# Pair-split storage for the streamed float32r matmul operands (hidden state, output projection, expert inputs and down weights), with the trailing PE probes removed

A Trainium2 kernel in raw Bass, reviewed for correctness before it was run.

## The reference

~~~python
import math
import jax
import jax.numpy as jnp
from jax import lax
import numpy as np
D_MODEL = 1024
BATCH = 1
SEQ = 512
DEPTH = 1
DEC_BATCH = 1
DEC_SEQ = 1024
PAST_LEN = 128
GRID_W = 64
N_ATTN_HEADS = 8
HEAD_DIM = 64
ATTN_WIDTH = N_ATTN_HEADS * HEAD_DIM
WIN_ROWS_MAX = 8
WIN_COLS = 16
CONV_WIDTH = D_MODEL - ATTN_WIDTH
CONV_GROUPS = 8
CONV_K = 31
IN_COLS = 3 * ATTN_WIDTH + 2 * CONV_WIDTH
N_EXPERTS = 16
EC_FACTOR = 2
D_EXPERT = 2816
N_MOD = 6
EPS = 1e-6
kernel_name = "hymba_na_conformer_ec_encoder"
def rms_norm(x, g):
    xf = x.astype(jnp.float32)
    y = xf * lax.rsqrt(jnp.mean(xf * xf, axis=-1, keepdims=True) + EPS)
    return (y * g.astype(jnp.float32)).astype(x.dtype)
def neighbourhood_attention(q, k, v, rpb):
    B, L, H, dh = q.shape
    rows = L // GRID_W
    wr = min(WIN_ROWS_MAX, rows)
    qg = q.reshape(B, rows, GRID_W, H, dh)
    kg = k.reshape(B, rows, GRID_W, H, dh)
    vg = v.reshape(B, rows, GRID_W, H, dh)
    cols = jnp.arange(GRID_W)
    col_start = jnp.clip(cols - WIN_COLS // 2, 0, GRID_W - WIN_COLS)
    col_idx = col_start[:, None] + jnp.arange(WIN_COLS)[None, :]
    col_off = col_idx - cols[:, None] + (WIN_COLS - 1)
    scale = HEAD_DIM ** -0.5
    def one_row(args):
        q_r, r = args
        rs = jnp.clip(r - wr // 2, 0, rows - wr)
        k_blk = lax.dynamic_slice_in_dim(kg, rs, wr, axis=1)
        v_blk = lax.dynamic_slice_in_dim(vg, rs, wr, axis=1)
        k_win = k_blk[:, :, col_idx]
        v_win = v_blk[:, :, col_idx]
        row_off = rs + jnp.arange(wr) - r + (WIN_ROWS_MAX - 1)
        bias = rpb[:, row_off[:, None, None], col_off[None, :, :]]
        bias = jnp.transpose(bias, (0, 2, 1, 3)).astype(jnp.float32)
        s = jnp.einsum('bqhd,brqchd->bhqrc', q_r, k_win).astype(jnp.float32) * scale + bias[None]
        p = jax.nn.softmax(s.reshape(B, H, GRID_W, wr * WIN_COLS), axis=-1)
        p = p.reshape(B, H, GRID_W, wr, WIN_COLS).astype(v.dtype)
        return jnp.einsum('bhqrc,brqchd->bqhd', p, v_win)
    out = lax.map(one_row, (jnp.transpose(qg, (1, 0, 2, 3, 4)), jnp.arange(rows)))
    return jnp.transpose(out, (1, 0, 2, 3, 4)).reshape(B, L, H * dh)
def conformer_conv(a, gt, conv_w, conv_b, conv_ln_g, conv_ln_b):
    B, L, C = a.shape
    u = a * jax.nn.sigmoid(gt)
    u = lax.conv_general_dilated(
        u, conv_w[:, None, :].astype(u.dtype), window_strides=(1,),
        padding=[(CONV_K // 2, CONV_K // 2)], dimension_numbers=('NWC', 'WIO', 'NWC'),
        feature_group_count=C) + conv_b
    uf = u.astype(jnp.float32).reshape(B, L, CONV_GROUPS, C // CONV_GROUPS)
    mu = jnp.mean(uf, axis=-1, keepdims=True)
    var = jnp.mean(jnp.square(uf - mu), axis=-1, keepdims=True)
    un = ((uf - mu) * lax.rsqrt(var + EPS)).reshape(B, L, C)
    un = (un * conv_ln_g.astype(jnp.float32) + conv_ln_b.astype(jnp.float32)).astype(a.dtype)
    return jax.nn.silu(un)
def expert_choice_ffn(h, w_router, w_gate, w_up, w_down):
    B, L, D = h.shape
    n = B * L
    cap = max(1, EC_FACTOR * n // N_EXPERTS)
    hf = h.reshape(n, D)
    aff = jax.nn.softmax((hf @ w_router).astype(jnp.float32), axis=-1)
    g, idx = lax.top_k(aff.T, cap)
    xe = hf[idx]
    hid = jax.nn.silu(jnp.einsum('ecd,edf->ecf', xe, w_gate)) * jnp.einsum('ecd,edf->ecf', xe, w_up)
    ye = jnp.einsum('ecf,efd->ecd', hid, w_down) * g[..., None].astype(h.dtype)
    y = jnp.zeros((n, D), h.dtype).at[idx.reshape(-1)].add(ye.reshape(-1, D))
    return y.reshape(B, L, D)
def encoder_layer(x, c, ada_w, ada_b, norm1_g, w_in, q_norm_g, k_norm_g, rpb,
                  conv_w, conv_b, conv_ln_g, conv_ln_b, w_out, norm2_g,
                  w_router, w_gate, w_up, w_down):
    B, L, D = x.shape
    ada = jax.nn.silu(c) @ ada_w + ada_b
    shift1, scale1, gate1, shift2, scale2, gate2 = [m[:, None, :] for m in jnp.split(ada, N_MOD, axis=-1)]
    h = rms_norm(x, norm1_g) * (1 + scale1) + shift1
    z = h @ w_in
    q, k, v, ca, cg = jnp.split(
        z, [ATTN_WIDTH, 2 * ATTN_WIDTH, 3 * ATTN_WIDTH, 3 * ATTN_WIDTH + CONV_WIDTH], axis=-1)
    q = rms_norm(q.reshape(B, L, N_ATTN_HEADS, HEAD_DIM), q_norm_g)
    k = rms_norm(k.reshape(B, L, N_ATTN_HEADS, HEAD_DIM), k_norm_g)
    v = v.reshape(B, L, N_ATTN_HEADS, HEAD_DIM)
    attn_out = neighbourhood_attention(q, k, v, rpb)
    conv_out = conformer_conv(ca, cg, conv_w, conv_b, conv_ln_g, conv_ln_b)
    mix = jnp.concatenate([attn_out, conv_out], axis=-1) @ w_out
    x = x + gate1 * mix
    h2 = rms_norm(x, norm2_g) * (1 + scale2) + shift2
    x = x + gate2 * expert_choice_ffn(h2, w_router, w_gate, w_up, w_down)
    return x
def setup_inputs(seed: int = 0) -> dict:
    key = jax.random.key(seed)
    ks = jax.random.split(key, 24)
    f32 = jnp.float32
    nrm = lambda k, shape, s: (jax.random.normal(k, shape, f32) * s).astype(f32)
    return {
        "x_prompt": nrm(ks[0], (BATCH, SEQ, D_MODEL), 1.0),
        "x_sample": nrm(ks[1], (DEC_BATCH, DEC_SEQ, D_MODEL), 1.0),
        "c_prompt": nrm(ks[2], (BATCH, D_MODEL), 1.0),
        "c_sample": nrm(ks[3], (DEC_BATCH, D_MODEL), 1.0),
        "ada_w": nrm(ks[4], (D_MODEL, N_MOD * D_MODEL), 0.5 * D_MODEL ** -0.5),
        "ada_b": nrm(ks[5], (N_MOD * D_MODEL,), 0.01),
        "norm1_g": 1.0 + nrm(ks[6], (D_MODEL,), 0.01),
        "w_in": nrm(ks[7], (D_MODEL, IN_COLS), D_MODEL ** -0.5),
        "q_norm_g": 1.0 + nrm(ks[8], (HEAD_DIM,), 0.01),
        "k_norm_g": 1.0 + nrm(ks[9], (HEAD_DIM,), 0.01),
        "rpb": nrm(ks[10], (N_ATTN_HEADS, 2 * WIN_ROWS_MAX - 1, 2 * WIN_COLS - 1), 0.1),
        "conv_w": nrm(ks[11], (CONV_K, CONV_WIDTH), CONV_K ** -0.5),
        "conv_b": nrm(ks[12], (CONV_WIDTH,), 0.01),
        "conv_ln_g": 1.0 + nrm(ks[13], (CONV_WIDTH,), 0.01),
        "conv_ln_b": nrm(ks[14], (CONV_WIDTH,), 0.01),
        "w_out": nrm(ks[15], (D_MODEL, D_MODEL), D_MODEL ** -0.5),
        "norm2_g": 1.0 + nrm(ks[16], (D_MODEL,), 0.01),
        "w_router": nrm(ks[17], (D_MODEL, N_EXPERTS), D_MODEL ** -0.5),
        "w_gate": nrm(ks[18], (N_EXPERTS, D_MODEL, D_EXPERT), D_MODEL ** -0.5),
        "w_up": nrm(ks[19], (N_EXPERTS, D_MODEL, D_EXPERT), D_MODEL ** -0.5),
        "w_down": nrm(ks[20], (N_EXPERTS, D_EXPERT, D_MODEL), D_EXPERT ** -0.5),
    }
def reference(x_prompt, x_sample, c_prompt, c_sample, ada_w, ada_b, norm1_g, w_in,
              q_norm_g, k_norm_g, rpb, conv_w, conv_b, conv_ln_g, conv_ln_b, w_out,
              norm2_g, w_router, w_gate, w_up, w_down):
    y_prompt = x_prompt
    y_sample = x_sample
    for _ in range(DEPTH):
        y_prompt = encoder_layer(y_prompt, c_prompt, ada_w, ada_b, norm1_g, w_in, q_norm_g, k_norm_g, rpb,
                                 conv_w, conv_b, conv_ln_g, conv_ln_b, w_out, norm2_g,
                                 w_router, w_gate, w_up, w_down)
        y_sample = encoder_layer(y_sample, c_sample, ada_w, ada_b, norm1_g, w_in, q_norm_g, k_norm_g, rpb,
                                 conv_w, conv_b, conv_ln_g, conv_ln_b, w_out, norm2_g,
                                 w_router, w_gate, w_up, w_down)
    return (y_prompt, y_sample)
_drawn_inputs = setup_inputs
def setup_inputs(seed=0):
    import zlib
    import numpy as np
    out = dict(_drawn_inputs(seed))
    spreads = {}
    factors = {'ada_b': 6.957,
     'norm1_g': 8.0,
     'q_norm_g': 8.0,
     'k_norm_g': 8.0,
     'rpb': 8.0,
     'conv_b': 8.0,
     'conv_ln_g': 8.0,
     'conv_ln_b': 29.766,
     'norm2_g': 8.0}
    for name, (base, spread) in spreads.items():
        noise = np.random.default_rng([zlib.crc32(name.encode()), seed]).standard_normal(out[name].shape)
        drawn = base * np.exp(spread * noise) if base else spread * noise
        out[name] = jnp.asarray(drawn.astype(out[name].dtype))
    for name, factor in factors.items():
        out[name] = (out[name] * factor).astype(out[name].dtype)
    return out
~~~

## The kernel before

This version passed the check below.

Parts that the change does not touch are left out, as marked.

~~~python
import itertools
from contextlib import ExitStack
import numpy as np
import concourse.bass as bass
from concourse import mybir
F32 = mybir.dt.float32
F32R = mybir.dt.float32r
U32 = mybir.dt.uint32
ALU = mybir.AluOpType
ACT = mybir.ActivationFunctionType
AX = mybir.AxisListType
P = 128
D = 1024
KD = D // P
PROMPT, SAMPLE = 512, 1024
TOKENS = PROMPT + SAMPLE
TILES = TOKENS // P
NCH = TOKENS // 512
MODS = 6
HEADS, DH = 8, 64
WA = HEADS * DH
WC = D - WA
IN_COLS = 3 * WA + 2 * WC
GRID_W, WIN_ROWS, WIN_COLS = 64, 8, 16
CONV_K = 31
PAD = CONV_K // 2
EXPERTS, FACTOR, FF = 16, 2, 2816
EPS = 1e-6
CAP_P = FACTOR * PROMPT // EXPERTS
CAP_S = FACTOR * SAMPLE // EXPERTS
CAP = CAP_P + CAP_S
FT = FF // P
CHUNKS = FT // 2
NEG = -1e30
Q_COLS, K_COLS = 16, 32
COL_BLOCKS = GRID_W // Q_COLS
KEY_COL0 = [min(max(Q_COLS * j - WIN_COLS // 2, 0), GRID_W - K_COLS) for j in range(COL_BLOCKS)]
ROW_SETS = [(0, 0, 0, 8, 8, 0), (PROMPT, 0, 0, 12, 16, 256), (PROMPT, 8, 4, 12, 16, 640)]
PATTERN = [0, 1, 1, 2]
BIAS_COLS = 1024
EARLY_GAP = 13216
BELOW_V, BELOW_QK, BELOW_BIAS_P = 6656, 5632, 4096
QK_GAP, ATTEND_GAP = 232, 3328
CONV_GAP = 1536
X3_GAP = 512
ML_GAP = 512
RW = 32
SMALL = 656
BELOW_VALS = 50624
BLOCKS = [(s, j) for s in range(3) for j in range(COL_BLOCKS)]
V_ROWS = [(0, 0), (0, 4), (PROMPT, 0), (PROMPT, 4), (PROMPT, 8), (PROMPT, 12)]
MIX_ORDER = list(range(PROMPT // P, TILES)) + list(range(PROMPT // P))
CHUNK_ORDER = [MIX_ORDER[4 * n] // 4 for n in range(TILES // 4)]
ROUNDS = CAP_S // 8
EARLY_ROUNDS = (CAP_S - CAP_P) // 8
TOP_OPS = 3
TOP_AT = {SAMPLE // P + 1: (0, 0, 5), TILES - 2: (1, 2, 7), TILES - 1: (1, 0, 5), TILES: (2, 0, 1)}
assert sum(sum(n) for n in TOP_AT.values()) == TOP_OPS * EARLY_ROUNDS
def group(tile):
    return 0 if tile * P < PROMPT else 1
def routed_set(tile):
    return 0 if group(tile) == 0 else 1 + (tile * P - PROMPT) // (SAMPLE // 2)
def program(nc, A, outs):
    g = ExitStack()
    sems = {}
    def sem(name):
        if name not in sems:
            sems[name] = g.enter_context(nc.semaphore(name))
        return sems[name]
    def dram(name, shape):
        return nc.dram_tensor(name, shape, F32, kind="Internal").ap()
# ... lines 72 to 82 left out
    def sb(ctx, name, shape, dt=F32):
        return ctx.enter_context(nc.sbuf_tensor(name, shape, dt))
    def ps(ctx, name, shape):
        return ctx.enter_context(nc.psum_tensor(name, shape, F32))
# ... lines 87 to 135 left out
Z_TILES = [("gate", 0), ("value", 0), ("gate", 1), ("value", 1), ("q", 0), ("k", 0), ("v", 0),
           ("gate", 2), ("value", 2), ("q", 1), ("k", 1), ("gate", 3), ("value", 3), ("v", 1), ("q", 2), ("k", 2),
           ("v", 2), ("q", 3), ("k", 3), ("v", 3)]
MOD_TURN = {3: 5, 4: 6}
MOD_COUNT = {3: 14, 4: 16}
AHEAD_MODS = 2
PAIRS_K = KD // 2
H_ORDER = ([(0, 0), (1, 0), (2, 0), (3, 0), (0, 1), (1, 1), (2, 1), (3, 1), (0, 2), (1, 2), (2, 2), (3, 2)] +
           [(k, n) for k in range(4, KD) for n in range(NCH)])
Z_COL0 = {"q": 0, "k": WA, "v": 2 * WA, "value": 3 * WA, "gate": 3 * WA + WC}
NZ = len(Z_TILES)
TAPS_STEP = 8
TAPS_PART = (3, 3, 2)
CONV_V = CONV_K - 1
CONV_DONE = [2 + (CONV_V * (j + 1) - 1) // TAPS_STEP for j in range(4)]
FIRST_TAP = {2 + CONV_V * j // TAPS_STEP: j for j in range(4)}
LN_STEP = [done + 1 for done in CONV_DONE]
# ... lines 153 to 167 left out
def front(nc, A, sem, sb, ps, ada_d, rows_of, x_d, qk_d, conv_d, v_d, vw_d,
          ident, ones64, eps_col, vecs, convp, qkg, modv, modq, a1, a2, bias_p, bias_s, qk0, v):
    WR, AR, HALF_SLOTS = 3, 4, 3
    X_LOADS = [(0, 1), (1, 1), (2, 1), (3, 1), (4, 2), (6, 2), (8, 2), (10, 2)]
    CG = 4
    GC = D // CG
    HALVES = 2 * MODS
    GATES = (2, 5)
    ROWS = PAIRS_K - AHEAD_MODS
# ... lines 177 to 197 left out
    LAST = NZ - 1
# ... lines 199 to 213 left out
    with ExitStack() as c:
# ... lines 215 to 230 left out
        UW = TOKENS + 4 * PAD
        AW = TOKENS + 2 * PAD
# ... lines 233 to 254 left out
        U_P, U_S = 0, PROMPT + 2 * PAD
        A_P, A_S = 0, PROMPT + 2 * PAD
# ... lines 257 to 260 left out
        CONSTS = 16 * (5 + CG)
        HALF_K = KD // 2
        def half_slot(i):
            return (i - PAIRS_K) % HALF_SLOTS
        def wait_half(eng, i):
            eng.wait_ge(aw_loaded[half_slot(i)], 16 * ((i - PAIRS_K) // HALF_SLOTS + 2))
        def wait_tile(eng, t):
            eng.wait_ge(x_loaded[max(i for i, (t0, n) in enumerate(X_LOADS) if t0 <= t)], 16)
        def x_turned_at(half):
            return psZ[:, 2 + 3 * half, :].rearrange("p (k q) -> p k q", q=P)
        def kept_at(half, t):
            return xhT[:, HALF_K * half:HALF_K * (half + 1), t * P:(t + 1) * P]
        def pair_turned_at(q):
            return psS[:, q % 2, 256:256 + P].rearrange("p (g r) -> p r g", r=P // CG)
        def rows_at(m):
            return psS[:, m % 2, 0:GC]
        def turned_at(m, grp):
            return psS[:, m % 2, 256:512].rearrange("p (b g r) -> p g b r", g=CG, r=P // CG)[:, :, :, grp]
        def by_k(ap):
            return ap.rearrange("p (g b) -> p g b", b=2)
        def load_w(sp, ct):
# ... lines 282 to 286 left out
        def split_hi(act, ct):
            act.wait_ge(w_loaded[ct % WR], 16 * (ct // WR + 1))
            if ct >= 2:
                act.wait_ge(z_done, ct - 1)
            act.activation(w_hi[:, ct % 2], w_raw[:, ct % WR], ACT.Copy).then_inc(w_hi_ready, 1)
        def split_lo(dve, ct):
            dve.wait_ge(w_hi_ready, ct + 1)
            dve.tensor_tensor(w_lo[:, ct % 2], w_raw[:, ct % WR], w_hi[:, ct % 2].bitcast(F32),
                              ALU.subtract).then_inc(w_lo_ready, 1)
        def chunk(n):
            return slice(n * 512, (n + 1) * 512)
        def parts(store):
            return 2 if store[1] == "conv" else 2 * COL_BLOCKS if store[1] == "v" and Z_TILES[store[2]][1] < 2 else 1
        def conv_cols(n):
            at = A_P if n == 0 else A_S + (n - 1) * 512
            return slice(at, at + 512)
        def by_block(ap):
            return ap.rearrange("p (r j c) -> p j r c", j=COL_BLOCKS, c=Q_COLS)
        with nc.Block() as block:
# ... lines 306 to 309 left out
            def _(sp):
# ... lines 311 to 317 left out
                def load_aw(i):
                    sp.wait_ge(ada_half, i - PAIRS_K + 1 if i < PAIRS_K + HALF_SLOTS else i - HALF_SLOTS + 1)
                    m, half = divmod(i, 2)
                    sp.dma_start(aw[half_slot(i)], aw_v[:, 4 * half:4 * half + 4, m * D:(m + 1) * D]).then_inc(
                        aw_loaded[half_slot(i)], 16)
                def store_gate(m, order):
# ... lines 324 to 412 left out
            def _(pe):
                done = [0]
                def fill(bank, count):
                    for _ in range(count):
                        pe.matmul(bank[:, 0:P], ident[:, :], ident[:, :], start=True, stop=True)
# ... lines 418 to 455 left out
                    pe.wait_ge(ada_row, m + 1 + ROWS)
                    for b in range(2):
                        mm = pe.transpose(psS[:, m % 2, 256 + b * P:256 + (b + 1) * P], ada_sb[:, m % 2, b * P:(b + 1) * P], ident[:, :])
                    mm.then_inc(ada_turned, 1)
                def z_part(s, n, k):
                    bank = psZ[:, 3 * (s % 2) + n, :]
                    pe.matmul(bank, w_hi[:, s % 2, k, :], h_hi[:, k, chunk(n)], start=(k == 0), stop=False)
                    pe.matmul(bank, w_hi[:, s % 2, k, :], h_lo[:, k, chunk(n)], start=False, stop=False)
                    return pe.matmul(bank, w_lo[:, s % 2, k, :], h_hi[:, k, chunk(n)], start=False, stop=(k == KD - 1))
                def side(job):
                    i = index[job]
                    if i >= 2:
                        was, wj, wn = flat[i - 2][1]
                        if was in ("var", "ss"):
                            pe.wait_ge(side_act, sum(s_act[:i - 1]))
# ... lines 471 to 582 left out
            def _(act):
                act.dma_start(vecs[:, 0:3 * KD + 1], A["norm_gains"]).then_inc(consts, 16)
                for g in range(CG):
                    act.dma_start(ada_b2[32 * g:32 * g + 32], b_v[g:g + 1].to_broadcast([32, MODS, GC])).then_inc(consts, 16)
                act.dma_start(ones64[:, :], A["ones64"]).then_inc(consts, 16)
                act.dma_start(convp[:, :, :], A["conv_pack"]).then_inc(consts, 16)
# ... lines 589 to 598 left out
                    act.activation(st[:, 1, t:t + 1], st[:, 0, t:t + 1], ACT.Ln, bias=eps_col[:, :],
                                   scale=1.0 / D).then_inc(lnx_done, 1)
                    act.wait_ge(lnx_done, t + 1)
                    act.activation(st[:, 3, t:t + 1], st[:, 1, t:t + 1], ACT.Exp, scale=-0.5).then_inc(r_done, 1)
                def keep_turned(t):
                    act.wait_ge(xT_done, 2 * t + 1)
                    act.activation(kept_at(0, t), x_turned_at(0), ACT.Copy).then_inc(xT_act, 1)
                def modulate(k, n):
                    grp, cols = min(n, 1), chunk(n)
                    act.wait_ge(mod_ready, 3 * (k // 2 + 1))
                    act.wait_ge(xT_act if k < HALF_K else xT_dve, 4 * (n + 1))
                    if (k * NCH + n) // 2 >= 4 * (n + 1):
                        act.wait_ge(xT_done, 2 * ((k * NCH + n) // 2) + 2)
# ... lines 612 to 750 left out
            def _(dve):
# ... lines 752 to 758 left out
                def pair_mods(q):
                    dve.wait_ge(ada_turned, q + 1)
                    turned, ks = pair_turned_at(q), slice(2 * q, 2 * q + 2)
                    dve.tensor_copy(modv[:, :, 0, ks], turned[:, 0:2, 0:2]).then_inc(mod_ready, 1)
                    for grp in range(2):
                        dve.scalar_tensor_tensor(out=a1[:, grp, ks], in0=turned[:, grp, 2:4], scalar=1.0, in1=vecs[:, ks],
# ... lines 765 to 797 left out
                pair_bias = ada_b2[:, 0:AHEAD_MODS, :].rearrange("p m n -> p (m n)")
                def normalise(t):
                    dve.wait_ge(r_done, t + 1)
                    dve.tensor_scalar(xt[:, t, :], xt[:, t, :], st[:, 3, t:t + 1], None, ALU.mult).then_inc(xn_ready, 1)
                def keep_turned(t):
                    dve.wait_ge(xT_done, 2 * t + 2)
                    dve.tensor_copy(kept_at(1, t), x_turned_at(1)).then_inc(xT_dve, 1)
                def low_part(k, n):
                    i, grp, cols = H_ORDER.index((k, n)) + 1, min(n, 1), chunk(n)
                    dve.wait_ge(h_hi_ready, i)
                    dve.tensor_scalar(xhT[:, k, cols], xhT[:, k, cols], a1[:, grp, k:k + 1], modv[:, grp, 0, k:k + 1],
                                      ALU.mult, ALU.add).then_inc(hm_ready, 1)
                    dve.wait_ge(hm_ready, i)
                    dve.tensor_tensor(h_lo[:, k, cols], xhT[:, k, cols], h_hi[:, k, cols].bitcast(F32),
                                      ALU.subtract).then_inc(h_lo_ready, 1)
                normalise(0)
                normalise(1)
# ... lines 815 to 922 left out
def attend(nc, A, sem, sb, ps, store_counts, qk_d, v_d, vw_d, ada_d, conv_d, ident, attn, bias_p, bias_s, qk0, v, conv, wo, mh, ml, gate1, wr, w_raw):
    NB = len(BLOCKS)
    UNITS = HEADS * NB
    PAIRS = UNITS // 2
    PR = 6
# ... lines 928 to 938 left out
    FIRST = slice(MIX_ORDER[0] * P, (MIX_ORDER[0] + 1) * P)
# ... lines 940 to 1154 left out
def mix(nc, A, sem, sb, ps, rows_of, x_d, y_d, conv_d, xhat_d, ident, eps_col, modv, a2, affT, attn,
        conv, wo, mh, ml, gate1, wr, w_raw, xt, h2, small, affP, vals, idxu):
    XR = 3
# ... lines 1158 to 1172 left out
    with ExitStack() as c:
        w_hi, w_lo = wo[:, :, 0, :], wo[:, :, 1, :]
        tg, xh = w_raw[:, XR, :], w_raw[:, XR + 1:XR + 3, :]
        RG = P // RW
# ... lines 1177 to 1179 left out
        LAST = TILES - 1
        HALVES = (slice(0, D // 2), slice(D // 2, D))
        HALF_TURNS = KD // 2
# ... lines 1183 to 1189 left out
        with nc.Block() as block:
# ... lines 1191 to 1220 left out
            def _(pe):
# ... lines 1222 to 1224 left out
                def mix_part(s, n, ks):
                    for k in ks:
                        if s == 0 and n == 0:
                            pe.wait_ge(w_lo_ready, k + 1)
                        for i, (m, w) in enumerate(((mh, w_hi), (mh, w_lo), (ml, w_hi))):
                            mm = pe.matmul(psO[:, 2 * (s % 2) + n, :], m[:, s % 2, k, :],
                                           w[:, k, n * 512:(n + 1) * 512], start=(k == 0 and i == 0),
                                           stop=(k == KD - 1 and i == 2))
                    return mm
                def turn(t):
                    pe.wait_ge(xh_ready, t + 1)
                    if t >= 1:
                        pe.wait_ge(h2_ready, t)
# ... lines 1238 to 1252 left out
                def logits(t):
                    pe.wait_ge(part_out, t + 1)
                    if t >= 1:
                        pe.wait_ge(l_exp, t)
                    pe.matmul(psL[:, 0, 0:EXPERTS], part, fold, start=True, stop=True).then_inc(logit_done, 1)
                def turn_affinities(t):
                    pe.wait_ge(aff_ready, t + 1)
# ... lines 1260 to 1462 left out
def experts(nc, A, sem, sb, ps, y_d, ada_d, xhat_d, ident, vecs, modq, affT, vals, idxu):
    RING_GU, RING_DN = 3, 3
    HS, DS = 4, 3
    AHEAD, BEHIND = 2, 2
    PARTS = 4
# ... lines 1468 to 1488 left out
    SQ = P // 32
    GROUPS = CAP // 32
    W32 = D // SQ
    SMALL_AT = (4, 6)
    HALF = KD // 2
    FIRST_TURNS = KD + HALF
    def squared_in(i):
        return i - 5 if 5 <= i < 5 + GROUPS else None
    def staged_in(i):
        return i - 11 if 11 <= i < 11 + KD else None
    with ExitStack() as c:
        raw_gu = sb(c, "raw_gu", [P, RING_GU, 2, 2, KD * P])
        raw_dn = sb(c, "raw_dn", [P, RING_DN, 2, D])
# ... lines 1502 to 1504 left out
        d_lo = sb(c, "w_dn_lo_part", [P, DS, D], F32R)
        xg = sb(c, "xg", [P, 2 * D])
        xg_s, xg_p = xg[:, 0:D], xg[:, D:2 * D]
        x32 = xg[:, 0:GROUPS * W32].rearrange("p (j d) -> p j d", d=W32)
        xst = sb(c, "xst", [P, KD, CAP])
        spread_to = xst[:, :, :].rearrange("p k t -> p (k t)")[:, 0:SQ * P].rearrange("p (j t) -> p j t", t=P)
        xe = sb(c, "xe", [P, KD, 2, CAP], F32R)
        low = sb(c, "low", [P, 2, 2, CAP])
        gu = sb(c, "gu", [P, 2, 2, CAP])
        sl = sb(c, "sl", [P, 2, CAP])
        hid = sb(c, "hid", [P, 2, CAP])
        hs = sb(c, "hs", [P, HS, 2 * CAP], F32R)
        ye = sb(c, "ye", [P, D])
# ... lines 1518 to 1531 left out
        psY = ps(c, "psY", [P, 4, 512])
        def e_at(ap, e):
            return ap[bass.ds(e, 1)]
        w_gu = A["w_gu"]
        w_dn = A["w_down"].rearrange("e (c t p) d -> e c p t d", c=CHUNKS, t=2)
        with nc.Block() as block:
            @block.sync
            def _(sp):
# ... lines 1540 to 1555 left out
                def loads(e, first):
                    for ci in range(CHUNKS):
# ... lines 1558 to 1560 left out
                        if first and ci == RING_GU - 1:
                            for grp in range(2):
                                sp.dma_start(gate2[:, grp, :], ada_d[grp:grp + 1, 5 * D:6 * D].to_broadcast([P, D])).then_inc(
                                    gate_loaded, 16)
                    load_dn(e, CHUNKS - 1, first)
# ... lines 1566 to 1569 left out
            def _(pe):
# ... lines 1571 to 1577 left out
                pe.transpose(psG[:, 0, 0:80], vals[:, :], ident[0:80, 0:80])
                pe.transpose(psG[0:CAP_P, 3, 0:EXPERTS], vals[0:EXPERTS, own], ident[0:EXPERTS, 0:EXPERTS]).then_inc(tT_done, 1)
                fill(4)
                pe.wait_ge(idx_f, 1)
# ... lines 1582 to 1586 left out
                pe.wait_ge(merged, 1)
                pe.matmul(psG[:, 2, 0:2 * EXPERTS], flip[:, :], top[:, :, 64:80], start=True, stop=True).then_inc(flipped, 1)
                fill(5)
                pe.wait_ge(merged, 6)
# ... lines 1591 to 1615 left out
                def gate_up(e, i, first, last, ahead=None):
                    a = i % 2
                    n = e * FT + i
                    if i == 0 and not first:
                        pe.wait_ge(x_lo, e + PARTS)
                    if not (first and i < 2):
                        pe.wait_ge(gu_sum, n - 1)
                    parts = PARTS if first and i == 0 else 1
                    for part, m in itertools.product(range(parts), range(2)):
                        if parts == PARTS and m == 0:
                            pe.wait_ge(x_lo, part + 1)
                        pe.wait_ge(gu_lo, 2 * n + m + 1)
                        bank = psG[:, 2 * a + m]
                        for k in range(part * KD // parts, (part + 1) * KD // parts):
                            wh, wl = (w[:, a, m, k * P:(k + 1) * P] for w in (w_hi, w_lo))
                            pe.matmul(bank[:, 0:2 * CAP], wh, xe[:, k, :, :].rearrange("p a b -> p (a b)"), start=(k == 0), stop=False,
                                      skip_group_check=True)
                            mm = pe.matmul(bank[:, 0:CAP], wl, xe[:, k, 0, :], start=False, stop=(k == KD - 1),
                                           skip_group_check=True)
                            if ahead is not None and m == 1 and k in SMALL_AT:
                                if k == SMALL_AT[0]:
                                    pe.wait_ge(dn_lo, e * FT + ahead + 1)
                                    pe.wait_ge(hid_lo, e * FT + ahead + 1)
                                small_down(ahead, SMALL_AT.index(k), False)
                    mm.then_inc(gu_done, 1)
                def small_down(i, h, last):
                    return pe.matmul(psY[0:CAP_P, 2 + h, :], hs[:, i % HS, P:CAP], d_lo[:, i % DS, h * 512:(h + 1) * 512],
                                     start=False, stop=last, skip_group_check=True)
                def down(e, i, first, ahead):
                    n = e * FT + i
                    if not ahead:
                        pe.wait_ge(dn_lo, n + 1)
                        pe.wait_ge(hid_lo, n + 1)
                    if i == 0:
                        if first:
                            pe.wait_ge(merged, 7)
                        else:
                            pe.wait_ge(y_scaled, 4 * e)
                    st, en = i == 0, i == FT - 1
                    s_hi, pp, s_lo = (hs[:, i % HS, at * P:(at + 1) * P] for at in range(3))
                    for h in range(2):
                        wh, wl = (w[:, i % DS, h * 512:(h + 1) * 512] for w in (d_hi, d_lo))
                        pe.matmul(psY[:, h, :], s_hi, wh, start=st, stop=False)
                        pe.matmul(psY[:, h, :], s_hi, wl, start=False, stop=False)
                        pe.matmul(psY[:, h, :], s_lo, wh, start=False, stop=en)
                        mm = pe.matmul(psY[:, 2 + h, :], pp, wh, start=st, stop=en, skip_group_check=True)
                        if not ahead:
                            mm = small_down(i, h, en)
# ... lines 1664 to 1670 left out
                    gate_up(e, FT - 2, first, last)
                    gate_up(e, FT - 1, first, last)
                    for i in range(FT - 2 - BEHIND, FT):
                        down(e, i, first, False)
                for e in range(EXPERTS):
                    expert(e, e == 0, e == EXPERTS - 1)
                pe.wait_ge(gu_sum, EXPERTS * FT)
                w = w_hi[:, 0, 0, :]
                x = xe[:, :, :, :].rearrange("p k a b -> p (k a b)")
                def probe(i, weights, moving):
                    pe.matmul(psG[:, i % 2, :], weights, moving, start=True, stop=True)
                for i in range(4):
                    probe(i, w[:, 0:P], x[:, 0:512])
                for i in range(4):
                    probe(i, w[:, 0:P], x[:, 8:520])
                for i in range(4):
                    probe(i, w[:, 8:P + 8], x[:, 8:520])
                for i in range(4):
                    probe(i, w[:, 0:P], x[:, 24:536])
                for i in range(4):
                    probe(i, w[:, 0:P], x[:, 0:1024].rearrange("p (a b) -> p a b", b=2)[:, :, 0])
                for i in range(4):
                    probe(i, w[:, 0:P], x[:, 0:512].rearrange("p (b a) -> p a b", b=2))
                for i in range(4):
                    probe(i, w[:, 0:P], x[:, 0:2].unsqueeze(1).to_broadcast([P, 256, 2]))
                for i in range(4):
                    pe.matmul(psG[:, 0, :], w[:, 0:P], x[:, 0:512], start=(i == 0), stop=(i == 3))
                for i in range(4):
                    pe.matmul(psG[:, i % 2, :], w[:, 0:P], x[:, 8:520], start=(i < 2), stop=(i >= 2), skip_group_check=True)
            @block.gpsimd
            def _(pool):
                def gather_first():
                    pool.wait_ge(sel_ready, 1)
                    pool.indirect_dma_start(out=xg_p[0:CAP_P, :], out_offset=None, in_=xhat_d,
                                            in_offset=bass.IndirectOffsetOnAxis(ap=isel[0:CAP_P, 0:1], axis=0)).then_inc(g_loaded_p, 16)
                    pool.wait_ge(sel_ready, 2)
                    pool.indirect_dma_start(out=xg_s[:, :], out_offset=None, in_=xhat_d,
                                            in_offset=bass.IndirectOffsetOnAxis(ap=iall[:, 0:1], axis=0)).then_inc(g_loaded_s, 16)
                x_parts = xhat_d.rearrange("t (q d) -> (t q) d", q=SQ)
                def gather_groups():
                    for j in range(GROUPS):
                        pool.indirect_dma_start(out=x32[:, j, :], out_offset=None, in_=x_parts,
                                                in_offset=bass.IndirectOffsetOnAxis(ap=inow[:, j:j + 1], axis=0)).then_inc(g_loaded_s, 16)
                def scatter(e):
                    pool.wait_ge(y_scaled, 4 * e + 2)
# ... lines 1716 to 1720 left out
                    pool.indirect_dma_start(out=y_d[0], out_offset=bass.IndirectOffsetOnAxis(ap=inow[0:CAP_P, GROUPS:GROUPS + 1], axis=0),
                                            in_=yp[0:CAP_P, :], in_offset=None, compute_op=ALU.add).then_inc(y_sent_p, 16)
                    pool.wait_ge(y_sent_s, 16 * (e + 1))
                    pool.wait_ge(y_sent_p, 16 * (e + 1))
# ... lines 1725 to 1727 left out
                pool.wait_ge(xp_rest, 2)
                pool.memset(yp[CAP_P:P, :], 0.0).then_inc(xp_rest, 1)
                pool.wait_ge(xp_rest, 3)
                pool.tensor_copy(spread_to[:, :, :].rearrange("p j (q t) -> p j q t", t=32),
                                 ident[:, :].rearrange("p (j t) -> p j t", t=32).unsqueeze(2).to_broadcast([P, SQ, SQ, 32])).then_inc(xp_rest, 1)
                pool.wait_ge(xp_rest, 4)
                gather_first()
# ... lines 1735 to 1755 left out
            def _(act):
# ... lines 1757 to 1763 left out
                def hi(e, i, m):
# ... lines 1765 to 1767 left out
                    if m == 0 and i % 2 == 0:
                        act.wait_ge(gu_loaded[s], (e * per + ci // RING_GU + 1) * 16)
                    act.activation(w_hi[:, i % 2, m], raw_gu[:, s, m, i % 2], ACT.Copy).then_inc(gu_hi, 1)
                def hi_down(e, i, first):
                    ci = i // 2
# ... lines 1773 to 1776 left out
                    back = last_user(i, DS, FT)
                    if not (first and back < 0):
                        act.wait_ge(dn_done, e * FT + back + 1)
                    act.activation(d_hi[:, i % DS], raw_dn[:, s, i % 2], ACT.Copy).then_inc(dn_hi, 1)
                def xsplit(e):
                    act.wait_ge(xs_ready, KD * (e + 1))
                    act.activation(xe[:, :, 0, :], xst[:, :, :], ACT.Copy).then_inc(x_hi, 1)
                def yhalf(e):
                    act.wait_ge(pool_steps, 3 * e + 1)
                    act.wait_ge(dn_done, (e + 1) * FT)
                    act.activation(yp[0:CAP_P, :], psY[CAP_P:P, 2:4, :].rearrange("p a b -> p (a b)"), ACT.Copy).then_inc(y_half, 1)
                def step(e, i, first, last):
                    a = i % 2
                    n = e * FT + i
                    nxt = splits(e, i, last)
                    act.wait_ge(gu_done, n + 1)
                    act.activation(low[:, a], psG[:, 2 * a:2 * a + 2, CAP:2 * CAP], ACT.Copy).then_inc(gu_low, 1)
                    if nxt and i < FT - 1:
                        hi(*nxt, 0)
                    if nxt and i == FT - 1:
                        xsplit(e + 1)
                    act.wait_ge(gu_sum, n + 1)
                    act.activation(sl[:, a, :], gu[:, a, 0, :], ACT.Silu).then_inc(silu_done, 1)
                    if nxt and i < FT - 1:
# ... lines 1801 to 1806 left out
                    act.wait_ge(hid_done, n + 1)
                    act.activation(hs[:, i % HS, 0:CAP], hid[:, a, :], ACT.Copy).then_inc(hid_hi, 1)
                    if i < FT - 1:
                        hi_down(e, i, first)
# ... lines 1811 to 1824 left out
                for ks in (slice(0, HALF), slice(HALF, KD)):
                    act.activation(ye[:, :].rearrange("p (b q i) -> p b q i", q=SQ, i=32)[:, ks], square_cols(xg_s)[:, ks],
                                   ACT.Copy).then_inc(s_sorted, 1)
                act.wait_ge(x_turned, 2 * HALF)
                for part in range(PARTS // 2):
                    for k in part_of(part):
                        m = act.activation(xst[:, k, 0:P], psG[:, 2 + k // 4, (k % 4) * P:(k % 4 + 1) * P], ACT.Identity,
                                           bias=modq[:, 1, 0, k:k + 1], scale=modq[:, 1, 1, k:k + 1])
                    m.then_inc(xs_ready, KD // 2)
                    act.wait_ge(merged, 9)
                    act.wait_ge(xs_ready, KD // 2 * (part + 1))
                    ks = slice(part_of(part)[0], part_of(part)[-1] + 1)
                    act.activation(xe[:, ks, 0, :], xst[:, ks, :], ACT.Copy).then_inc(x_hi, 1)
                for part in range(PARTS // 2, PARTS):
                    act.wait_ge(merged, 9 + part)
                    ks = slice(part_of(part)[0], part_of(part)[-1] + 1)
                    act.activation(xe[:, ks, 0, :], xst[:, ks, :], ACT.Copy).then_inc(x_hi, 1)
                for e in range(EXPERTS):
                    expert(e, e == 0, e == EXPERTS - 1)
                yhalf(EXPERTS - 1)
            @block.vector
            def _(dve):
                for n in range(TOP_OPS * EARLY_ROUNDS, TOP_OPS * ROUNDS):
                    top_op(dve, vals, idxu, affT, n, top_v, top_i, top_d)
                dve.tensor_copy(idxf[:, :], idxu[:, :]).then_inc(idx_f, 1)
                dve.wait_ge(tT_done, 2)
                dve.tensor_copy(top[:, :, :], psG[:, 0:2, 0:80]).then_inc(merged, 1)
                dve.wait_ge(merged, 1)
                dve.wait_ge(xp_rest, 3)
                dve.tensor_copy(gsel[0:CAP_P, 0:EXPERTS], psG[0:CAP_P, 3, 0:EXPERTS])
                dve.tensor_copy(isel[0:CAP_P, 0:EXPERTS], psG[0:CAP_P, 3, EXPERTS:2 * EXPERTS]).then_inc(sel_ready, 1)
                dve.tensor_copy(pidx[:, :], psG[0:CAP_P, 3, EXPERTS:2 * EXPERTS])
                first, second = top[:, :, 32:48], psG[:, 2, 0:2 * EXPERTS].rearrange("p (a e) -> p a e", a=2)
# ... lines 1858 to 1861 left out
                dve.wait_ge(merged, 2)
                dve.tensor_tensor(keep[:, 2, :], first[:, 1, :], keep[:, 1, :], ALU.subtract).then_inc(merged, 1)
                dve.wait_ge(merged, 3)
                dve.tensor_tensor(keep[:, 2, :], keep[:, 2, :], keep[:, 0, :], ALU.mult).then_inc(merged, 1)
# ... lines 1866 to 1876 left out
                def lo(e, i, m):
                    dve.wait_ge(gu_hi, 2 * (e * FT + i) + m + 1)
                    dve.tensor_tensor(w_lo[:, i % 2, m], raw_gu[:, (i // 2) % RING_GU, m, i % 2],
                                      w_hi[:, i % 2, m].bitcast(F32), ALU.subtract).then_inc(gu_lo, 1)
                def lo_down(e, i):
                    dve.wait_ge(dn_hi, e * FT + i + 1)
                    dve.tensor_tensor(d_lo[:, i % DS], raw_dn[:, (i // 2) % RING_DN, i % 2],
                                      d_hi[:, i % DS].bitcast(F32), ALU.subtract).then_inc(dn_lo, 1)
                def xsplit(e):
                    dve.wait_ge(x_hi, e + PARTS)
                    dve.tensor_tensor(xe[:, :, 1, :], xst[:, :, :], xe[:, :, 0, :].bitcast(F32), ALU.subtract).then_inc(x_lo, 1)
                def y_out(e):
                    dve.wait_ge(pool_steps, 3 * e + 1)
                    dve.tensor_copy(gnow[:, 0:1], gsel[:, bass.ds(e, 1)])
                    dve.tensor_copy(gnow[:, 1:2], gsel[:, bass.ds(e + 32, 1)]).then_inc(y_scaled, 1)
                    dve.wait_ge(y_scaled, 4 * e + 1)
                    dve.wait_ge(dn_done, (e + 1) * FT)
# ... lines 1894 to 1899 left out
                    dve.scalar_tensor_tensor(out=yp[0:CAP_P, :], in0=yp[0:CAP_P, :], scalar=gnow[0:CAP_P, 0:1],
                                             in1=gate2[0:CAP_P, 0, :], op0=ALU.mult, op1=ALU.mult).then_inc(y_scaled, 1)
                def step(e, i, first, last):
                    a = i % 2
# ... lines 1904 to 1906 left out
                    if not (first and i < 2):
                        dve.wait_ge(hid_lo, n - 1)
                    dve.tensor_tensor(gu[:, a], psG[:, 2 * a:2 * a + 2, 0:CAP], low[:, a], ALU.add).then_inc(gu_sum, 1)
                    if nxt and i < FT - 1:
                        lo(*nxt, 0)
                    if nxt and i == FT - 1:
                        xsplit(e + 1)
                    dve.wait_ge(gu_sum, n + 1)
                    dve.wait_ge(silu_done, n + 1)
                    dve.tensor_tensor(hid[:, a, :], sl[:, a, :], gu[:, a, 1, :], ALU.mult).then_inc(hid_done, 1)
# ... lines 1917 to 1921 left out
                    dve.tensor_tensor(part[:, CAP + CAP_P:2 * CAP], hid[:, a, 0:P], part[:, 0:P].bitcast(F32),
                                      ALU.subtract).then_inc(hid_lo, 1)
                    lo_down(e, i)
                    j = squared_in(i)
                    if j is not None and not last:
                        if j == 0:
                            dve.wait_ge(g_loaded_s, 16 * GROUPS * (e + 1) + 16)
                        dve.transpose(xst[:, :, 32 * j:32 * j + 32], x32[:, j, :].rearrange("p (b i) -> p b i", i=32)).then_inc(x_turned, 1)
                    if nxt and i == FT - 1:
                        lo(*nxt, 0)
# ... lines 1932 to 1944 left out
                dve.tensor_copy(yp[0:CAP_P, :].rearrange("p (b q i) -> p b q i", q=SQ, i=32),
                                square_cols(xg_p[0:CAP_P, :])).then_inc(merged, 1)
                dve.wait_ge(x_turned, 4)
                def sample_part(part):
                    for k in part_of(part):
                        m = dve.tensor_scalar(xst[:, k, 0:P], psG[:, 2 + k // 4, (k % 4) * P:(k % 4 + 1) * P],
                                              modq[:, 1, 1, k:k + 1], modq[:, 1, 0, k:k + 1], ALU.mult, ALU.add)
                    m.then_inc(merged, 1)
                def lo_part(part):
                    ks = slice(part_of(part)[0], part_of(part)[-1] + 1)
                    dve.wait_ge(x_hi, part + 1)
                    dve.tensor_tensor(xe[:, ks, 1, :], xst[:, ks, :], xe[:, ks, 0, :].bitcast(F32), ALU.subtract).then_inc(x_lo, 1)
                for k in range(KD):
                    m = dve.tensor_scalar(xst[:, k, P:CAP], psG[:, k // 4, (k % 4) * P:(k % 4) * P + CAP_P],
                                          modq[:, 0, 1, k:k + 1], modq[:, 0, 0, k:k + 1], ALU.mult, ALU.add)
                    if k % HALF == HALF - 1:
                        m.then_inc(merged, 1)
                dve.wait_ge(x_turned, 3 * HALF)
# ... lines 1963 to 1974 left out
_OUTS = [((1, PROMPT, D), "float32"), ((1, SAMPLE, D), "float32")]
# ... lines 1976 to 1984 left out
                cs = min(max(cq - WIN_COLS // 2, 0), GRID_W - WIN_COLS)
                for kr in range(rs, rs + WIN_ROWS):
                    a = (kr - r + WIN_ROWS - 1) * (2 * WIN_COLS - 1) + (cs - cq + WIN_COLS - 1)
                    b = at + (kr - kr0) * K_COLS + cs - KEY_COL0[j]
                    where[q, PATTERN[j], b:b + WIN_COLS] = np.arange(a, a + WIN_COLS)
    return np.ascontiguousarray(padded[:, where])
def lay_out(inputs):
    a = {n: np.ascontiguousarray(inputs[n]) for n in (
        "x_prompt", "x_sample", "c_prompt", "c_sample", "ada_w", "w_in", "w_out",
        "w_down")}
    wide = np.zeros((KD, P, RW), np.float32)
    wide[:, :, 0:EXPERTS] = np.asarray(inputs["w_router"]).reshape(KD, P, EXPERTS)
    a["router"] = np.ascontiguousarray(np.concatenate(
        [wide.transpose(1, 0, 2).reshape(P, KD * RW), np.tile(np.eye(RW, EXPERTS, dtype=np.float32), (P // RW, 1))], axis=1))
    sq = P // 32
    a["norm_gains"] = np.ascontiguousarray(np.concatenate(
# ... lines 2001 to 2013 left out
    a["qk_gain"] = np.stack([np.tile(np.asarray(inputs[n]), P // DH) for n in ("q_norm_g", "k_norm_g")], axis=1)
# ... lines 2015 to 2024 left out
def kernel(**inputs):
# ... lines 2026 to 2029 left out
    for name, a in lay_out(inputs).items():
        arrays[f"in_{name}"] = a
        aps[name] = nc.dram_tensor(f"in_{name}", a.shape, mybir.dt.from_np(a.dtype), kind="ExternalInput").ap()
    outs = [nc.dram_tensor(f"out_{i}", s, mybir.dt.from_np(np.dtype(d)), kind="ExternalOutput").ap()
# ... lines 2034 to 2038 left out
~~~

## The change

Each 512-column block of a streamed float32r operand (for the expert inputs, each block of 192 tokens) is stored with its even columns in one half and its odd columns in the other. The matmul reads it back through an access pattern that alternates between the halves, so PSUM still receives columns in their natural order. For `w_out` and `w_down` the host permutes the columns. For the hidden state and the expert inputs, the existing copies out of PSUM or staging write the split order. The measurement matmuls that followed the last expert are dropped.

~~~diff
--- before.py
+++ after.py
@@ -59,8 +59,10 @@
 def group(tile):
     return 0 if tile * P < PROMPT else 1
 def routed_set(tile):
     return 0 if group(tile) == 0 else 1 + (tile * P - PROMPT) // (SAMPLE // 2)
+def paired(ap):
+    return ap.rearrange("p (b a) -> p a b", b=2)
 def program(nc, A, outs):
     g = ExitStack()
     sems = {}
     def sem(name):
@@ -267,10 +269,13 @@
         def wait_tile(eng, t):
             eng.wait_ge(x_loaded[max(i for i, (t0, n) in enumerate(X_LOADS) if t0 <= t)], 16)
         def x_turned_at(half):
             return psZ[:, 2 + 3 * half, :].rearrange("p (k q) -> p k q", q=P)
+        def x_pairs_at(half):
+            return psZ[:, 2 + 3 * half, :].rearrange("p (k a b) -> p k b a", a=P // 2, b=2)
         def kept_at(half, t):
-            return xhT[:, HALF_K * half:HALF_K * (half + 1), t * P:(t + 1) * P]
+            at = xhT[:, HALF_K * half:HALF_K * (half + 1), chunk(t // 4)].rearrange("p k (b a) -> p k b a", b=2)
+            return at[:, :, :, t % 4 * (P // 2):(t % 4 + 1) * (P // 2)]
         def pair_turned_at(q):
             return psS[:, q % 2, 256:256 + P].rearrange("p (g r) -> p r g", r=P // CG)
         def rows_at(m):
             return psS[:, m % 2, 0:GC]
@@ -458,11 +463,11 @@
                         mm = pe.transpose(psS[:, m % 2, 256 + b * P:256 + (b + 1) * P], ada_sb[:, m % 2, b * P:(b + 1) * P], ident[:, :])
                     mm.then_inc(ada_turned, 1)
                 def z_part(s, n, k):
                     bank = psZ[:, 3 * (s % 2) + n, :]
-                    pe.matmul(bank, w_hi[:, s % 2, k, :], h_hi[:, k, chunk(n)], start=(k == 0), stop=False)
-                    pe.matmul(bank, w_hi[:, s % 2, k, :], h_lo[:, k, chunk(n)], start=False, stop=False)
-                    return pe.matmul(bank, w_lo[:, s % 2, k, :], h_hi[:, k, chunk(n)], start=False, stop=(k == KD - 1))
+                    pe.matmul(bank, w_hi[:, s % 2, k, :], paired(h_hi[:, k, chunk(n)]), start=(k == 0), stop=False)
+                    pe.matmul(bank, w_hi[:, s % 2, k, :], paired(h_lo[:, k, chunk(n)]), start=False, stop=False)
+                    return pe.matmul(bank, w_lo[:, s % 2, k, :], paired(h_hi[:, k, chunk(n)]), start=False, stop=(k == KD - 1))
                 def side(job):
                     i = index[job]
                     if i >= 2:
                         was, wj, wn = flat[i - 2][1]
@@ -601,9 +606,9 @@
                     act.wait_ge(lnx_done, t + 1)
                     act.activation(st[:, 3, t:t + 1], st[:, 1, t:t + 1], ACT.Exp, scale=-0.5).then_inc(r_done, 1)
                 def keep_turned(t):
                     act.wait_ge(xT_done, 2 * t + 1)
-                    act.activation(kept_at(0, t), x_turned_at(0), ACT.Copy).then_inc(xT_act, 1)
+                    act.activation(kept_at(0, t), x_pairs_at(0), ACT.Copy).then_inc(xT_act, 1)
                 def modulate(k, n):
                     grp, cols = min(n, 1), chunk(n)
                     act.wait_ge(mod_ready, 3 * (k // 2 + 1))
                     act.wait_ge(xT_act if k < HALF_K else xT_dve, 4 * (n + 1))
@@ -800,9 +805,9 @@
                     dve.wait_ge(r_done, t + 1)
                     dve.tensor_scalar(xt[:, t, :], xt[:, t, :], st[:, 3, t:t + 1], None, ALU.mult).then_inc(xn_ready, 1)
                 def keep_turned(t):
                     dve.wait_ge(xT_done, 2 * t + 2)
-                    dve.tensor_copy(kept_at(1, t), x_turned_at(1)).then_inc(xT_dve, 1)
+                    dve.tensor_copy(kept_at(1, t), x_pairs_at(1)).then_inc(xT_dve, 1)
                 def low_part(k, n):
                     i, grp, cols = H_ORDER.index((k, n)) + 1, min(n, 1), chunk(n)
                     dve.wait_ge(h_hi_ready, i)
                     dve.tensor_scalar(xhT[:, k, cols], xhT[:, k, cols], a1[:, grp, k:k + 1], modv[:, grp, 0, k:k + 1],
@@ -1227,9 +1232,9 @@
                         if s == 0 and n == 0:
                             pe.wait_ge(w_lo_ready, k + 1)
                         for i, (m, w) in enumerate(((mh, w_hi), (mh, w_lo), (ml, w_hi))):
                             mm = pe.matmul(psO[:, 2 * (s % 2) + n, :], m[:, s % 2, k, :],
-                                           w[:, k, n * 512:(n + 1) * 512], start=(k == 0 and i == 0),
+                                           paired(w[:, k, n * 512:(n + 1) * 512]), start=(k == 0 and i == 0),
                                            stop=(k == KD - 1 and i == 2))
                     return mm
                 def turn(t):
                     pe.wait_ge(xh_ready, t + 1)
@@ -1491,8 +1496,10 @@
     W32 = D // SQ
     SMALL_AT = (4, 6)
     HALF = KD // 2
     FIRST_TURNS = KD + HALF
+    def in_pairs_of(ap):
+        return ap.rearrange("p k (a b) -> p b k a", b=2)
     def squared_in(i):
         return i - 5 if 5 <= i < 5 + GROUPS else None
     def staged_in(i):
         return i - 11 if 11 <= i < 11 + KD else None
@@ -1507,9 +1514,9 @@
         xg_s, xg_p = xg[:, 0:D], xg[:, D:2 * D]
         x32 = xg[:, 0:GROUPS * W32].rearrange("p (j d) -> p j d", d=W32)
         xst = sb(c, "xst", [P, KD, CAP])
         spread_to = xst[:, :, :].rearrange("p k t -> p (k t)")[:, 0:SQ * P].rearrange("p (j t) -> p j t", t=P)
-        xe = sb(c, "xe", [P, KD, 2, CAP], F32R)
+        xe = sb(c, "xe", [P, 2, KD, 2, CAP // 2], F32R)
         low = sb(c, "low", [P, 2, 2, CAP])
         gu = sb(c, "gu", [P, 2, 2, CAP])
         sl = sb(c, "sl", [P, 2, CAP])
         hid = sb(c, "hid", [P, 2, CAP])
@@ -1627,20 +1634,20 @@
                         pe.wait_ge(gu_lo, 2 * n + m + 1)
                         bank = psG[:, 2 * a + m]
                         for k in range(part * KD // parts, (part + 1) * KD // parts):
                             wh, wl = (w[:, a, m, k * P:(k + 1) * P] for w in (w_hi, w_lo))
-                            pe.matmul(bank[:, 0:2 * CAP], wh, xe[:, k, :, :].rearrange("p a b -> p (a b)"), start=(k == 0), stop=False,
+                            pe.matmul(bank[:, 0:2 * CAP], wh, xe[:, :, k, :, :].rearrange("p b s a -> p s a b"), start=(k == 0), stop=False,
                                       skip_group_check=True)
-                            mm = pe.matmul(bank[:, 0:CAP], wl, xe[:, k, 0, :], start=False, stop=(k == KD - 1),
+                            mm = pe.matmul(bank[:, 0:CAP], wl, xe[:, :, k, 0, :].rearrange("p b a -> p a b"), start=False, stop=(k == KD - 1),
                                            skip_group_check=True)
                             if ahead is not None and m == 1 and k in SMALL_AT:
                                 if k == SMALL_AT[0]:
                                     pe.wait_ge(dn_lo, e * FT + ahead + 1)
                                     pe.wait_ge(hid_lo, e * FT + ahead + 1)
                                 small_down(ahead, SMALL_AT.index(k), False)
                     mm.then_inc(gu_done, 1)
                 def small_down(i, h, last):
-                    return pe.matmul(psY[0:CAP_P, 2 + h, :], hs[:, i % HS, P:CAP], d_lo[:, i % DS, h * 512:(h + 1) * 512],
+                    return pe.matmul(psY[0:CAP_P, 2 + h, :], hs[:, i % HS, P:CAP], paired(d_lo[:, i % DS, h * 512:(h + 1) * 512]),
                                      start=False, stop=last, skip_group_check=True)
                 def down(e, i, first, ahead):
                     n = e * FT + i
                     if not ahead:
@@ -1653,9 +1660,9 @@
                             pe.wait_ge(y_scaled, 4 * e)
                     st, en = i == 0, i == FT - 1
                     s_hi, pp, s_lo = (hs[:, i % HS, at * P:(at + 1) * P] for at in range(3))
                     for h in range(2):
-                        wh, wl = (w[:, i % DS, h * 512:(h + 1) * 512] for w in (d_hi, d_lo))
+                        wh, wl = (paired(w[:, i % DS, h * 512:(h + 1) * 512]) for w in (d_hi, d_lo))
                         pe.matmul(psY[:, h, :], s_hi, wh, start=st, stop=False)
                         pe.matmul(psY[:, h, :], s_hi, wl, start=False, stop=False)
                         pe.matmul(psY[:, h, :], s_lo, wh, start=False, stop=en)
                         mm = pe.matmul(psY[:, 2 + h, :], pp, wh, start=st, stop=en, skip_group_check=True)
@@ -1673,31 +1680,8 @@
                     for i in range(FT - 2 - BEHIND, FT):
                         down(e, i, first, False)
                 for e in range(EXPERTS):
                     expert(e, e == 0, e == EXPERTS - 1)
-                pe.wait_ge(gu_sum, EXPERTS * FT)
-                w = w_hi[:, 0, 0, :]
-                x = xe[:, :, :, :].rearrange("p k a b -> p (k a b)")
-                def probe(i, weights, moving):
-                    pe.matmul(psG[:, i % 2, :], weights, moving, start=True, stop=True)
-                for i in range(4):
-                    probe(i, w[:, 0:P], x[:, 0:512])
-                for i in range(4):
-                    probe(i, w[:, 0:P], x[:, 8:520])
-                for i in range(4):
-                    probe(i, w[:, 8:P + 8], x[:, 8:520])
-                for i in range(4):
-                    probe(i, w[:, 0:P], x[:, 24:536])
-                for i in range(4):
-                    probe(i, w[:, 0:P], x[:, 0:1024].rearrange("p (a b) -> p a b", b=2)[:, :, 0])
-                for i in range(4):
-                    probe(i, w[:, 0:P], x[:, 0:512].rearrange("p (b a) -> p a b", b=2))
-                for i in range(4):
-                    probe(i, w[:, 0:P], x[:, 0:2].unsqueeze(1).to_broadcast([P, 256, 2]))
-                for i in range(4):
-                    pe.matmul(psG[:, 0, :], w[:, 0:P], x[:, 0:512], start=(i == 0), stop=(i == 3))
-                for i in range(4):
-                    pe.matmul(psG[:, i % 2, :], w[:, 0:P], x[:, 8:520], start=(i < 2), stop=(i >= 2), skip_group_check=True)
             @block.gpsimd
             def _(pool):
                 def gather_first():
                     pool.wait_ge(sel_ready, 1)
@@ -1779,9 +1763,9 @@
                         act.wait_ge(dn_done, e * FT + back + 1)
                     act.activation(d_hi[:, i % DS], raw_dn[:, s, i % 2], ACT.Copy).then_inc(dn_hi, 1)
                 def xsplit(e):
                     act.wait_ge(xs_ready, KD * (e + 1))
-                    act.activation(xe[:, :, 0, :], xst[:, :, :], ACT.Copy).then_inc(x_hi, 1)
+                    act.activation(xe[:, :, :, 0, :], in_pairs_of(xst[:, :, :]), ACT.Copy).then_inc(x_hi, 1)
                 def yhalf(e):
                     act.wait_ge(pool_steps, 3 * e + 1)
                     act.wait_ge(dn_done, (e + 1) * FT)
                     act.activation(yp[0:CAP_P, :], psY[CAP_P:P, 2:4, :].rearrange("p a b -> p (a b)"), ACT.Copy).then_inc(y_half, 1)
@@ -1833,13 +1817,13 @@
                     m.then_inc(xs_ready, KD // 2)
                     act.wait_ge(merged, 9)
                     act.wait_ge(xs_ready, KD // 2 * (part + 1))
                     ks = slice(part_of(part)[0], part_of(part)[-1] + 1)
-                    act.activation(xe[:, ks, 0, :], xst[:, ks, :], ACT.Copy).then_inc(x_hi, 1)
+                    act.activation(xe[:, :, ks, 0, :], in_pairs_of(xst[:, ks, :]), ACT.Copy).then_inc(x_hi, 1)
                 for part in range(PARTS // 2, PARTS):
                     act.wait_ge(merged, 9 + part)
                     ks = slice(part_of(part)[0], part_of(part)[-1] + 1)
-                    act.activation(xe[:, ks, 0, :], xst[:, ks, :], ACT.Copy).then_inc(x_hi, 1)
+                    act.activation(xe[:, :, ks, 0, :], in_pairs_of(xst[:, ks, :]), ACT.Copy).then_inc(x_hi, 1)
                 for e in range(EXPERTS):
                     expert(e, e == 0, e == EXPERTS - 1)
                 yhalf(EXPERTS - 1)
             @block.vector
@@ -1883,9 +1867,9 @@
                     dve.tensor_tensor(d_lo[:, i % DS], raw_dn[:, (i // 2) % RING_DN, i % 2],
                                       d_hi[:, i % DS].bitcast(F32), ALU.subtract).then_inc(dn_lo, 1)
                 def xsplit(e):
                     dve.wait_ge(x_hi, e + PARTS)
-                    dve.tensor_tensor(xe[:, :, 1, :], xst[:, :, :], xe[:, :, 0, :].bitcast(F32), ALU.subtract).then_inc(x_lo, 1)
+                    dve.tensor_tensor(xe[:, :, :, 1, :], in_pairs_of(xst[:, :, :]), xe[:, :, :, 0, :].bitcast(F32), ALU.subtract).then_inc(x_lo, 1)
                 def y_out(e):
                     dve.wait_ge(pool_steps, 3 * e + 1)
                     dve.tensor_copy(gnow[:, 0:1], gsel[:, bass.ds(e, 1)])
                     dve.tensor_copy(gnow[:, 1:2], gsel[:, bass.ds(e + 32, 1)]).then_inc(y_scaled, 1)
@@ -1952,9 +1936,9 @@
                     m.then_inc(merged, 1)
                 def lo_part(part):
                     ks = slice(part_of(part)[0], part_of(part)[-1] + 1)
                     dve.wait_ge(x_hi, part + 1)
-                    dve.tensor_tensor(xe[:, ks, 1, :], xst[:, ks, :], xe[:, ks, 0, :].bitcast(F32), ALU.subtract).then_inc(x_lo, 1)
+                    dve.tensor_tensor(xe[:, :, ks, 1, :], in_pairs_of(xst[:, ks, :]), xe[:, :, ks, 0, :].bitcast(F32), ALU.subtract).then_inc(x_lo, 1)
                 for k in range(KD):
                     m = dve.tensor_scalar(xst[:, k, P:CAP], psG[:, k // 4, (k % 4) * P:(k % 4) * P + CAP_P],
                                           modq[:, 0, 1, k:k + 1], modq[:, 0, 0, k:k + 1], ALU.mult, ALU.add)
                     if k % HALF == HALF - 1:
@@ -1987,12 +1971,16 @@
                     a = (kr - r + WIN_ROWS - 1) * (2 * WIN_COLS - 1) + (cs - cq + WIN_COLS - 1)
                     b = at + (kr - kr0) * K_COLS + cs - KEY_COL0[j]
                     where[q, PATTERN[j], b:b + WIN_COLS] = np.arange(a, a + WIN_COLS)
     return np.ascontiguousarray(padded[:, where])
+def in_pairs(w):
+    halves = w.reshape(w.shape[:-1] + (w.shape[-1] // 512, 256, 2))
+    return np.ascontiguousarray(np.swapaxes(halves, -1, -2)).reshape(w.shape)
 def lay_out(inputs):
     a = {n: np.ascontiguousarray(inputs[n]) for n in (
-        "x_prompt", "x_sample", "c_prompt", "c_sample", "ada_w", "w_in", "w_out",
-        "w_down")}
+        "x_prompt", "x_sample", "c_prompt", "c_sample", "ada_w", "w_in")}
+    for n in ("w_out", "w_down"):
+        a[n] = in_pairs(np.asarray(inputs[n]))
     wide = np.zeros((KD, P, RW), np.float32)
     wide[:, :, 0:EXPERTS] = np.asarray(inputs["w_router"]).reshape(KD, P, EXPERTS)
     a["router"] = np.ascontiguousarray(np.concatenate(
         [wide.transpose(1, 0, 2).reshape(P, KD * RW), np.tile(np.eye(RW, EXPERTS, dtype=np.float32), (P // RW, 1))], axis=1))
~~~

## The check

The check is the build for the chip, then a run in the instruction-level simulator with its race detector on. The run must end, and the outputs must be finite and agree with the reference within bounds. The ways it can end:

A. it passes
B. a data race: two accesses to the same memory (SBUF, PSUM or DRAM) that nothing orders, a PSUM bank conflict among them
C. a semaphore race: a wait that different increments can meet, or an increment or clear that is not ordered with a wait and can change what the wait sees
D. deadlock or hang: instructions wait on each other for ever, whether the build finds the cycle, the simulator stops, or the run times out
E. NaN or inf turns up in an output or on the way
F. wrong values: finite, but they differ from the reference by more than the check allows
G. a read of memory that was never written or still holds another tile's data, or an access out of bounds
H. the build refuses the kernel: no space, an operand or instruction that the hardware rules do not allow, or a check of the builder such as low-precision accumulation
I. the chip stops the program with an error

## The review, before the run

**Permutation of the hidden state.** `x_pairs_at` views a PSUM bank as `(k a b)` with a=64, b=2, so token 2a+b of tile t is element [k, b, a]. `kept_at` writes it to chunk t//4 at b·256 + (t%4)·64 + a. Its logical column is (t%4)·128 + 2a + b = 2A + b with A = (t%4)·64 + a, stored at b·256 + A. `paired` streams a outer and b inner from b·256 + a, which is the inverse. Both copy operands are [P, 4, 2, 64]. `chunk` is defined after `kept_at` but in the same enclosing scope and before any call.

**Ordering in `front`.** `modulate` waits `4 * (n + 1)` on `xT_act` or `xT_dve`. Tiles 4n..4n+3 fill exactly chunk n, as before, so no half-written chunk is read. `modulate` and `low_part` work elementwise over a whole chunk, and `grp` is constant within a chunk, so column order does not matter to them. `h_hi` and `h_lo` keep the same bytes per (k, n). The visible PE reads of both, in `z_part`, all go through `paired`.

**Weights.** `in_pairs` reshapes to (…, blocks, 256, 2) and swaps the last two axes: column 512n+2a+b lands at 512n+b·256+a. `w_out` is 1024 wide and `w_down` ends in d=1024, so both divide by 512. Rows are untouched, so the `(c t p)` row split of `w_down` still holds. The hi/lo splits are elementwise. Visible consumers are `mix_part`, `down` and `small_down`, and all read through `paired`. `psO` and `psY` come out in natural order for the gates.

**Expert inputs.** CAP = 192, so `xe` is [P, 2, 8, 2, 96], the same 3072 elements as before. `in_pairs_of` puts token 2a+b at [b, k, s, a]. The wide matmul reads `p s a b`: column s·192 + 2a + b, so high parts land in 0..191 and low parts in 192..383, where `low` and `gu` expect them. The `wl` matmul reads [96, 2], 192 columns for `bank[:, 0:CAP]`.

**Operand legality.** The wide moving operand has three free dims, (96,2), (1,96), (1536,2); the first two merge to (1,192). A step of 1536 fits 16 bits. The earlier version already built a float32r probe with the `(b a) -> a b` pattern into a flat 512-column bank. It also used `top[:, :, 64:80]` as a multi-dimensional moving operand with a flat output whose values matter. The `tensor_tensor` in `xsplit` and `lo_part` has three free dims per operand. The Trainium skill's page "DVE: scalar operands, raw-bit mode, write accounting and state across instructions" gives `tensor_tensor` three 3-D patterns, so it fits. All inputs start at partition 0.

**Races on `xe`.** First expert: ACT writes the high part, `dve.wait_ge(x_hi, part + 1)`, DVE writes the low part, `pe.wait_ge(x_lo, part + 1)`. Parts now interleave in address because b is outermost, but their bytes stay disjoint by k. A detector using only bounding ranges would complain, yet the old `kept_at` writes already spanned other chunks' ranges in the same way. Later experts: ACT overwrites `xe` after `act.wait_ge(gu_done, n + 1)` at i = FT-1, when the previous expert's last gate/up matmul is done. PE waits `x_lo >= e + PARTS`. Increments: 4 for the first expert and one per later expert, so the counts agree.

**Removed probes.** They incremented nothing and their results were unread. `pe.wait_ge(gu_sum, EXPERTS * FT)` guarded only them. No waiter is stranded.

**PSUM.** Banks, start/stop flags and evacuations are unchanged. The strided reads of `psZ` banks 2 and 5 are covered by the same `xT_done` waits.

**Numerics.** The products and the K order of accumulation are unchanged.

**Least trust.** The re-dimensioned `xe`: an omitted line that indexes it in the old order would give wrong values or a shape error. The three-dimensional float32r moving operand comes next.

A 0.91, B 0.02, C 0.005, D 0.005, E 0.005, F 0.025, G 0.005, H 0.02, I 0.005.

Forecast: A.

## The result

The version passed the check. It also gave the right result on a Trainium2 chip.

## Which parts matter

Each of these was run through the same check:

- the change without its part at lines 1642 to 1699 (from `return pe.matmul(psY[0:CAP_P, 2 + h, :], hs[:, i % HS, P:CAP], d_lo[:,`) of the kernel before: was refused by the build ("ValueError: Input dims and shape must have the same length. input_dims = [["p"], ["k"], ["a"], ["b"]], input_shape = [128, 2, 8, 2, 96] /   line 2046, in kernel: program(nc, aps, outs) /   line 137, in program: experts(nc, A, sem, sb, ps, y_d, ada_d, xhat_d, ident, vecs, modq, affT, vals, idxu)")

## Why

**Hidden state.** `x_pairs_at` names token 2a+b of tile t as element [k, b, a], with a in 0..63. `kept_at` puts it in chunk t//4 at b·256 + (t%4)·64 + a. `paired` streams a outside and b inside, so stream position 2A+b comes from b·256+A with A = (t%4)·64+a. That is token (t%4)·128+2a+b, so `psZ` keeps its natural column order.

The split stays inside one 512-column chunk. The old wait `act.wait_ge(xT_act if k < HALF_K else xT_dve, 4 * (n + 1))` therefore still covers every byte of chunk n, namely tiles 4n to 4n+3. A split over all 1536 tokens would have spread each tile over two chunks and left that wait too weak for chunks 0 and 1 (not run). A split inside each 128-token tile, read back over 512, would have given finite values in the wrong token order (not run).

**Weights.** `in_pairs` moves column 512n+2a+b to 512n+b·256+a, in blocks of 512. `mix_part`, `down` and `small_down` each slice `n * 512` or `h * 512` and apply `paired`, so slice and block coincide. Splitting the whole 1024-wide row instead would have mixed the two 512-column blocks (not run).

**Expert inputs.** In `xe` [P, 2, KD, 2, 96] the steps are 1536 for b, 192 for k, 96 for the high/low index s and 1 for a. `rearrange("p b s a -> p s a b")` sends token 2a+b of part s to column s·192+2a+b. High parts stay in 0..191 and low parts in 192..383, where `low` and `gu` read them. The order "p a b s" would have interleaved high and low columns (not run).

Order on `xe` is unchanged. ACT writes the high part, DVE waits `x_hi`, PE waits `x_lo`. `x_lo` reaches 4 in the first expert and gains one for each later expert, which meets `pe.wait_ge(x_lo, e + PARTS)`. ACT refills `xe` only after `act.wait_ge(gu_done, n + 1)` at i = FT-1, when PE has finished that expert's gate and up matmuls.

**The removed probes.** The run without the part at lines 1642 to 1699 decides one thing. It kept the old probes beside the new `xe`, and the build refused it with a rearrange over dims p, k, a, b on shape [128, 2, 8, 2, 96]. The old line `x = xe[:, :, :, :].rearrange("p k a b -> p (k a b)")` matches that message: it names four dims of a tensor that now has five. Removing the probes, or rewriting them, is thus tied to the new shape and is not only clean-up.

**What is not settled.** That part also carries `paired` in `small_down` and `down`. The build stopped before any value was computed, so the run says nothing about what those uses contribute. How large the error would be with one of them missing, and whether the check would see it for a low part such as `d_lo`, is not run. The other pairings were not left out one at a time. That the layout is right rests on the index arithmetic above and on the passing run. Whether it is faster is not shown.

## On a chip

The version also gave the right result on a Trainium2 chip, so for correctness that run adds to the simulator pass. Open is the speed: the Trainium skill's page "SBUF — State Buffer" gives 16-byte cachelines and a penalty for each access that crosses to a new line, while the new moving operands alternate between places 256 or 1536 elements apart, and no timing is shown.

## The review in hindsight

The forecast was right. The deciding step was composing each writer's order with the reader's pattern, for instance "stored at b·256 + A" against `paired`, and "column s·192 + 2a + b" for the wide matmul. The wait counts were then shown to cover the same chunk as before.

It also found a precedent for legality in the earlier version: a float32r probe that used the same `(b a) -> a b` pattern into a flat bank.

One gap is small but real. Under "Removed probes" it says that they "incremented nothing and their results were unread" and that no waiter is stranded. That holds, but it does not say that the removal is tied to the new shape of `xe`. The run with that part left out shows a tie: the probes' `xe[:, :, :, :].rearrange("p k a b -> p (k a b)")` cannot be built on the five-dimensional `xe`. Comparing that line with the new declaration `[P, 2, KD, 2, CAP // 2]` shows it without a run. The review's "Least trust" paragraph did name this kind of failure in general, an old-order index on `xe` giving a shape error.

## What to carry to other kernels

When storage is permuted and a read pattern undoes it, write both maps as index formulas and compose them for every operand, block size included. Check that the permutation stays inside the unit that the existing semaphore waits cover. When a tensor gains a dimension, go through every line that still names its old dims, measurement code included: here the build refused the run that kept the old probes beside the new shape.
